# A change to a kernel

A Trainium2 kernel in raw Bass. Each change is traced through the code before it is run; then its result is given, and at the end why.

## The inputs

From the reference program:

~~~python
D_MODEL = 1024
BATCH = 1
SEQ = 256
DEPTH = 2
CTX_LEN = 256
GRID_W = 64
N_MOD = 6
CONV_DIM = 512
CONV_K = 31
MLA_HEADS = 8
Q_LORA = 384
KV_LORA = 256
QK_NOPE = 64
QK_ROPE = 32
V_HEAD = 64
QK_HEAD = QK_NOPE + QK_ROPE
AXIS_PAIRS = QK_ROPE // 4
ROPE_THETA = 10000.0
SOFTMAX_SCALE = 1.0 / math.sqrt(QK_HEAD)
Q_BLOCK = 128
GMLP_DIM = 512
GMLP_GROUPS = 8
GMLP_GROUP_DIM = GMLP_DIM // GMLP_GROUPS
CHUNK = 128
N_BRANCH = 3
COL_Q = 2 * CONV_DIM
COL_KV = COL_Q + Q_LORA
COL_KR = COL_KV + KV_LORA
COL_GM = COL_KR + QK_ROPE
COL_GATE = COL_GM + 2 * GMLP_DIM
IN_DIM = COL_GATE + N_BRANCH * D_MODEL
D_FF = 2816
N_EXPERTS = 8
TOP_K = 2
D_FF_EXPERT = 3584
MOE_BLOCK = 128
N_DENSE_LAYERS = (DEPTH + 1) // 2
N_MOE_LAYERS = DEPTH // 2
RMS_EPS = 1e-6
LN_EPS = 1e-5
kernel_name = "hybrid_conv_mla_gmlp_moe_dit"
~~~

The reference program's inputs, by name, type and shape:

~~~text
x: float32 [1, 256, 1024]
c: float32 [1, 1024]
ctx: float32 [1, 256, 1024]
c_ctx: float32 [1024]
w_mod: float32 [2, 1024, 6144]
b_mod: float32 [2, 6144]
norm_g: float32 [2, 4, 1024]
w_in: float32 [2, 1024, 5792]
b_gate: float32 [2, 3072]
conv_dw: float32 [2, 31, 512]
conv_db: float32 [2, 512]
conv_ln_g: float32 [2, 512]
conv_ln_b: float32 [2, 512]
w_conv_out: float32 [2, 512, 1024]
q_norm_g: float32 [2, 384]
w_uq: float32 [2, 384, 768]
kv_norm_g: float32 [2, 256]
w_ukv: float32 [2, 256, 1024]
w_attn_out: float32 [2, 512, 1024]
gmlp_ln_g: float32 [2, 512]
gmlp_ln_b: float32 [2, 512]
w_spatial: float32 [2, 8, 128, 128]
b_spatial: float32 [2, 8, 128]
w_gmlp_out: float32 [2, 512, 1024]
w_out: float32 [2, 1024, 1024]
ffn_w13: float32 [1, 1024, 5632]
ffn_w2: float32 [1, 2816, 1024]
router_w: float32 [1, 1024, 8]
moe_w13: float32 [1, 8, 1024, 7168]
moe_w2: float32 [1, 8, 3584, 1024]
~~~

## The kernel

This version passes the check below. Parts that the changes do not touch are left out, as marked.

~~~python
from contextlib import ExitStack
import numpy as np
import concourse.bass as bass
from concourse import mybir
F32 = mybir.dt.float32
F32R = mybir.dt.float32r
I32 = mybir.dt.int32
U32 = mybir.dt.uint32
ACT = mybir.ActivationFunctionType
ALU = mybir.AluOpType
AX = mybir.AxisListType
P = 128
D = 1024
KD = D // P
LAT = 256
# ... lines 16 to 27 left out
FF_GROUPS = (8, 8, 6)
EXPERTS = 8
FFE = 3584
SLOTS = 128
# ... lines 32 to 50 left out
NB = 7
HN = FFE // NB
KQ = HN // P
STEPS = []
# ... lines 55 to 72 left out
ECH = KD // 2 * HN
EN = 6 * NB
EN_LAST = len(LAST_CHUNKS)
ESPLIT = 3
BIG = 3
FEW = 64
SMALL_MIN, SMALL_MAX = 5, 10
BLOCKS = BIG + SMALL_MAX
MIXED = 2 * BIG
# ... lines 82 to 88 stand in the diff
    return k - 2 if k < EPRE else k if k < EN - 2 else k + EPRE
ORDER = sorted([(_b * EN + spot(_k) if _b or _k >= EPRE else _k, _b, _k) for _b in range(MIXED + 1) for _k in range(EN)])
# ... lines 91 to 173 left out
def build(nc, A, out):
    with ExitStack() as ctx:
        at = [16512]
        def place(name, shape, dt, where=None):
            size = 4 * int(np.prod(shape[1:]))
            if where is None:
                where = at[0]
                at[0] += (size + 31) // 32 * 32
            return nc.alloc_sbuf_tensor_at(name, shape, dt, offset=where)
        def sem(name):
            return ctx.enter_context(nc.semaphore(name))
        hres = place("hres", [P, KD, TOK], F32)
        par = [place(f"par{L}", [P, NPAR], F32) for L in range(LAYERS)]
        ident = place("ident", [P, P], F32)
# ... lines 188 to 203 left out
        negmax_at = at[0]
# ... lines 205 to 228 left out
        at[0] = gm0
# ... lines 230 to 273 left out
        eraw = [place(f"eraw{i}", [P, ECH], F32, w) for i, w in
# ... lines 275 to 278 left out
        at[0] = ring_a[4] + 4 * ECH
        rc = place("rc", [P, RC], F32)
# ... lines 281 to 287 stand in the diff
        niter_i = place("niter_i", [P, 2], I32)
        assert at[0] <= ah_at, (at[0], ah_at)
        U = rc[:, 0:128]
        tri = rc[:, 128:200].rearrange("p (b c) -> p b c", b=9)
        over24, off24, nth24 = [rc[:, w:w + 24].rearrange("p (r e) -> p r e", r=3) for w in (200, 224, 248)]
        key8, idx8, blk = rc[:, 272:280], rc[:, 280:288], rc[:, 288:288 + BLOCKS]
        at[0] = ring_c[8] + 4 * ECH
        xgf = place("xgf", [P, KD, FEW], F32, at[0])
# ... lines 296 to 306 left out
        rr = place("rr", [P, 2, 8], F32)
# ... lines 308 to 313 stand in the diff
        lim8 = place("lim8", [P, 8], F32)
        row0 = place("row0", [P, 8], F32)
        step8 = place("step8", [P, 8], F32)
# ... lines 317 to 327 left out
        before = place("before", [P, 9], F32)
        assert at[0] <= r0 + 4 * HN, (at[0], r0)
        at[0] = r0 + 4 * HN
# ... lines 331 to 335 left out
        macc_at = at[0]
# ... lines 337 to 339 left out
        of_e = place("of_e", [P, BLOCKS, 8], F32, macc_at + 4096)
        prod2 = place("prod2", [P, 2, BLOCKS, 8], F32, macc_at + 5120)
# ... lines 342 to 347 stand in the diff
        iota = place("iota", [P, SLOTS], F32, wsT_at + 2048)
        iota2 = place("iota2", [P, SLOTS], F32, wsT_at + 2560)
# ... lines 350 to 355 stand in the diff
        def gathered(i):
            return hres[:, i, LAT:TOK]
        ps = [ctx.enter_context(nc.psum_tensor(f"bank{i}", [P, 512], F32)) for i in range(8)]
        acc_bank = ps[0:2]
        STAT, MISC = ps[2], ps[3]
        sc_bank = ps[4:6]
        TB = ps[6]
# ... lines 363 to 368 stand in the diff
        par_landed = sem("par_landed")
# ... lines 370 to 420 left out
        e_lo = sem("e_lo")
# ... lines 422 to 433 left out
        xg_hi = sem("xg_hi")
# ... lines 435 to 442 left out
        y_hi = sem("y_hi")
# ... lines 444 to 451 left out
        rows_dram = [nc.dram_tensor(f"rows{i}", (LAT, 256), F32, kind="Internal").ap() for i in range(4)]
        rows_out = sem("rows_out")
        index_psum = sem("index_psum")
        index_ready = sem("index_ready")
        rows_in = sem("rows_in")
        y_dram = [nc.dram_tensor(f"y_rows{i}", (Y_ROWS // FEW, FEW, 256), F32, kind="Internal").ap() for i in range(4)]
        y_filled = sem("y_filled")
        y_out = sem("y_out")
        ys_out = sem("ys_out")
# ... lines 461 to 466 stand in the diff
        def streams(n):
            return [(0, LAT, 0)] + ([(LAT, TOK, 1)] if n == TOK else [])
# ... lines 469 to 495 left out
        def in_mixed(b):
            def place_of(k):
                m = FIRST_OF[b, k]
                slot, filled = ring_at(m)
                return slot, 16 * filled, N_SMALL[m] + 1
            return place_of
# ... lines 502 to 511 left out
        def _(sp):
# ... lines 513 to 556 left out
            def store_rows(unit, signal):
                for i in range(4):
                    sp.dma_start(y_dram[i][bass.ds(unit, 2)].rearrange("a p n -> (a p) n"),
                                 y32[:, 256 * i:256 * i + 256]).then_inc(signal, 16)
            def store_few(unit, signal):
                for i in range(4):
                    sp.dma_start(y_dram[i][bass.ds(unit, 1)].rearrange("a p n -> (a p) n"),
                                 y32s[FEW * (i % 2):FEW * (i % 2) + FEW, i // 2]).then_inc(signal, 16)
            def expert(b):
                return A["moe"][bass.ds(sp.value_load(ids_i[0:1, b], min_val=0, max_val=EXPERTS - 1), 1)]
            def wait_free(m):
                if m >= SWITCH + SRING:
                    of = m - SRING
                elif m >= SWITCH + RING:
                    sp.wait_ge(e_used, BIG * EN)
                    return
                else:
# ... lines 574 to 580 stand in the diff
            weights_of, known = {0: A["moe"][0:1]}, False
            for m in range(RING, SWITCH + EPRE + SRING):
                b, k = ORDER[m]
                wait_free(m)
                if b and b not in weights_of:
# ... lines 586 to 589 left out
                    col = b // 2 if b % 2 == 0 and b < MIXED else BIG + (b // 2 if b < MIXED else b - BIG)
# ... lines 591 to 593 left out
                if behind % EN == 0 and behind // EN < MIXED:
                    i = behind // EN
                    if i == 0:
                        sp.wait_ge(y_hi, 2)
# ... lines 598 to 604 stand in the diff
            with sp.Fori(0, n_last) as it:
                this, following = expert(bass.ds(it + 2 * BIG, 1)), expert(bass.ds(it + (2 * BIG + 1), 1))
                for c in range(EPRE, EN + EPRE):
                    sp.wait_ge(s_used, it * EN + (N_SMALL[SWITCH] + c + 1))
                    if c == EPRE + Y_AT:
                        sp.wait_ge(ys_hi, it * 2 + 2 * BIG)
# ... lines 611 to 614 left out
            for c in range(EPRE, EN - SRING):
                sp.wait_ge(s_used, n_last * EN + (N_SMALL[SWITCH] + c + 1))
# ... lines 617 to 627 left out
        def _(pool):
# ... lines 629 to 634 left out
            for i in range((MOD_ATT_1 - MOD_GAP) * KD):
# ... lines 636 to 638 left out
                    pool.wait_ge(mod_used, MOD_GAP * KD + i - MOD_B + 1)
# ... lines 640 to 648 stand in the diff
                pool.wait_ge(mod_used, max(i - MOD_A + 1, MOD_ATT_1 * KD))
                fetch_att(i)
            pool.wait_ge(chunk_used, len(CHUNK))
            pool.memset(y32[:], 0.0).then_inc(y_hi, 2)
# ... lines 653 to 659 left out
            for j in range(BLOCKS - 1):
                pool.wait_ge(index_ready, j + 1)
                if j:
                    pool.wait_ge(rows_in, 64 * j)
                rows = SLOTS if j % 2 and j + 1 < MIXED else FEW
                for i in range(4):
# ... lines 666 to 674 stand in the diff
                    for j, dst in ((0, macc[:, t, 256 * i:256 * i + 256]), (1, gathered(4 * t + i))):
                        pool.indirect_dma_start(dst, None, y_dram[i].rearrange("b p n -> (b p) n"),
# ... lines 677 to 680 left out
        def _(pe):
# ... lines 682 to 1086 left out
            pe.matmul(STAT[:, 16:24], ones[:], mask[:, 1, :], start=False, stop=True,
                      skip_group_check=True).then_inc(rank_psum, 1)
            pe.wait_ge(ft_ready, 4)
            def gather():
                for half in range(2):
                    for i in range(4):
                        k = 4 * half + i
                        for t in range(2):
# ... lines 1095 to 1113 stand in the diff
                for k in range(KD):
                    i = e + k // 4
                    if k % 4 == 0:
                        pe.wait_ge(e_lo, i + 1)
                    wh, wl = ehi[i % ESPLIT], elo[i % ESPLIT]
                    cols = slice(k % 4 * HN, (k % 4 + 1) * HN)
                    mm = mm3(acc_bank[which][:, 0:HN], xgh[:, k, :], xgl[:, k, :], wh[:, cols], wl[:, cols],
# ... lines 1121 to 1126 stand in the diff
                mm.then_inc(st_psum, 1)
            idle(acc_bank[1], 4)
# ... lines 1129 to 1136 left out
            def both_halves(bank_, stationary, chunk, k, first, last):
                for h in range(2):
                    cols = slice(k * HN + SHALF * h, k * HN + SHALF * (h + 1))
                    mm = pe.matmul(bank_[FEW * h:FEW * h + FEW, 0:SHALF], stationary, chunk[:, cols], start=first,
                                   stop=last, skip_group_check=True)
                return mm
            def landed(at_):
# ... lines 1144 to 1155 stand in the diff
                for m in range(4):
# ... lines 1157 to 1161 left out
                    for h in range(2):
                        of_half = slice(FEW * h, FEW * h + FEW)
                        pe.matmul(sct_bank[m][h][:, 0:SHALF], STr[of_half, t, :], ylast[of_half, half],
                                  start=True, stop=True, skip_group_check=True).then_inc(sct_psum, 1)
            def turn_hidden(count):
                pe.wait_ge(h_done, count)
# ... lines 1168 to 1170 left out
            def iteration(p):
                b, k = 2 * p, EPRE
# ... lines 1173 to 1183 stand in the diff
                            pe.wait_ge(hT_lo, p * NB + (q + 1))
# ... lines 1185 to 1187 left out
                        pe.wait_ge(e_lo, e + 1)
                        wh, wl = ehi[e % ESPLIT], elo[e % ESPLIT]
                        for i in range(KQ):
                            cols = slice(i * 512, (i + 1) * 512)
# ... lines 1192 to 1208 stand in the diff
                for kind, q, half in steps:
                    if kind == "slots":
                        if steps is LAST_STEPS:
                            pe.wait_ge(*y_taken)
                            pe.wait_ge(s_ready, b + 1)
                            turn_slots()
# ... lines 1215 to 1223 stand in the diff
                            mm = pe.transpose(ps[4][:, i * P:(i + 1) * P], hq[:, i * P:(i + 1) * P], ident[:])
                        mm.then_inc(hT_psum, 1)
                    elif kind == "w2":
                        if half == 0:
                            pe.wait_ge(hT_hi, done + (q + 1))
                        elif q == 0 and steps is LAST_STEPS:
                            pe.wait_ge(st_ready, 1)
                        if q == 0 and half == 0:
                            pe.wait_ge(*y_taken)
                        chunk = landed(own(k))
# ... lines 1234 to 1237 left out
                        k += 1
# ... lines 1239 to 1245 stand in the diff
                                pe.wait_ge(xg_hi, b * 2 + 4)
                            product13_few(which, following, 2 * which, done + q)
                        else:
                            if which == 0:
                                pe.wait_ge(xg_lo, following * 2 + 2)
                            product13(which, following * EN + 2 * which, done + q)
# ... lines 1252 to 1258 stand in the diff
            scatter()
            idle(STAT, 18)
            pe.wait_ge(rdiag_ready, 1)
            for pair in range(4):
                for i in range(2):
                    k = 2 * pair + i
                    for t in range(2):
                        mm = pe.matmul(ps[4 + pair][:, i * LAT + t * P:i * LAT + (t + 1) * P],
                                       macc[:, t, k * P:(k + 1) * P], rdiag[:, t, :], start=True, stop=True,
                                       skip_group_check=True)
                mm.then_inc(mt_psum, 1)
        @block.scalar
        def _(act):
# ... lines 1272 to 1281 left out
            def chain(ins):
                ins.then_inc(act_chain, 1)
                act.wait_ge(act_chain, n.next(act_chain))
# ... lines 1285 to 1552 left out
            def silu(e, count):
                act.wait_ge(e_used, e + 2)
                if count is not None:
                    act.wait_ge(h_done, count)
                nc.scalar.activation(sact[:], acc_bank[0][:, 0:HN], ACT.Silu).then_inc(silu_done, 1)
# ... lines 1558 to 1562 left out
            silu(0, None)
            for c in range(ESPLIT + 1, ESPLIT + EPRE):
# ... lines 1565 to 1573 stand in the diff
                nc.scalar.activation(sact[:, 0:SHALF], acc_bank[0][:, 0:SHALF], ACT.Silu).then_inc(silu_done, 1)
            def iteration(p):
                b, k = 2 * p, EPRE
                for kind, q, half in STEPS:
# ... lines 1578 to 1584 stand in the diff
                            act.wait_ge(y_out, p * 64 + 64)
                            nc.scalar.copy(y32[:, half * 512:half * 512 + 512], (STAT, MISC)[half][:]).then_inc(y_hi, 1)
                        k += 1
                    elif kind in ("a", "g") and q == NB:
                        if kind == "a":
                            silu_few(in_mixed(b + 1)(1), b * NB + q)
                    elif kind in ("a", "g"):
# ... lines 1592 to 1602 stand in the diff
                to_few = callable(following)
                for kind, q, half in steps:
                    if kind == "slots":
                        if steps is LAST_STEPS:
                            copy_slots()
                    elif kind == "turn":
                        act.wait_ge(hT_psum, done + (q + 1))
                        nc.scalar.copy(hTs[q % 2][:], ps[4][:, 0:SHALF].rearrange("p (k s) -> p k s", k=KQ)
                                       ).then_inc(hT_hi, 1)
                    elif kind == "w2":
                        if q == NB - 1:
                            act.wait_ge(s_used, own(k)[2])
                            if steps is STEPS:
                                if stored is not None:
                                    act.wait_ge(ys_out, stored)
                                nc.scalar.copy(y32s[:, half], (STAT, MISC)[half][:, 0:SHALF]).then_inc(ys_hi, 1)
                            else:
                                nc.scalar.copy(ylast[:, half], (STAT, MISC)[half][:, 0:SHALF]).then_inc(y_last, 1)
                        k += 1
                    elif kind in ("a", "g") and q < NB:
                        if kind == "a":
                            silu_few(own(k + 1), done + q)
                        elif q == NB - 1 and steps is STEPS:
                            act.wait_ge(s_used, own(k + 1)[2])
                            if to_few:
# ... lines 1628 to 1633 stand in the diff
                    elif kind == "a":
                        if to_few:
                            silu_few(following(1), done + q)
# ... lines 1637 to 1642 stand in the diff
                        round_e(following, ESPLIT + 3)
            for p in range(BIG):
# ... lines 1645 to 1662 left out
        def _(dve):
# ... lines 1664 to 1673 left out
            def chain(ins):
                ins.then_inc(dve_chain, 1)
                dve.wait_ge(dve_chain, n.next(dve_chain))
# ... lines 1677 to 1965 left out
            def rest_e(p, k):
# ... lines 1967 to 1970 left out
                dve.tensor_tensor(elo[e % ESPLIT][:], eraw[in_mixed(2 * p)(k)[0]][:], ehi[e % ESPLIT][:].bitcast(F32),
                                  ALU.subtract).then_inc(e_lo, 1)
            def rest_gathered(k):
                for half in range(2):
                    dve.wait_ge(xg_hi, k + (half + 1))
                    dve.tensor_tensor(xgl[:, 4 * half:4 * half + 4, :],
                                      ps[6 + half][:].rearrange("p (k s) -> p k s", k=4),
                                      xgh[:, 4 * half:4 * half + 4, :].bitcast(F32), ALU.subtract).then_inc(xg_lo, 1)
            def hidden(e, count):
# ... lines 1980 to 1986 stand in the diff
                return x.rearrange("p (o c) -> p o c", o=1).broadcast_to([P, 2, 8])
# ... lines 1988 to 1997 left out
            dve.tensor_tensor(mask[:], oh1[:], oh2[:], ALU.add).then_inc(mask_ready, 1)
            dve.wait_ge(mask_ready, 1)
            dve.tensor_tensor(ew[:, 0:2].rearrange("p (t o) -> p t o", o=1), top[:, :, 1:2], top[:, :, 0:1],
                              ALU.subtract).then_inc(e_exp, 1)
# ... lines 2002 to 2007 left out
            def each(x, n):
                return x.rearrange("p (o c) -> p o c", o=1).broadcast_to([P, n, 8])
            count8 = STAT[:, 16:24]
            chain(dve.scalar_tensor_tensor(fill[:], count8, 8.0, key8, ALU.mult, ALU.add))
            chain(dve.tensor_tensor(above[:], each(fill[:], 8), fill[:].rearrange("p (e o) -> p e o", o=1).broadcast_to(
# ... lines 2013 to 2019 stand in the diff
            chain(dve.tensor_reduce(before[:], prod9[:], AX.X, ALU.add))
# ... lines 2021 to 2029 left out
            chain(dve.tensor_reduce(ids_f[:], prod2[:, 0], AX.X, ALU.add))
            chain(dve.tensor_copy(ids_i[:], ids_f[:]))
# ... lines 2032 to 2046 stand in the diff
            hidden(2, 1)
            n_last = dve.value_load(niter_i[0:1, 1:2], min_val=SMALL_MIN - BIG - 1, max_val=SMALL_MAX - BIG - 1)
# ... lines 2049 to 2054 left out
                chain(dve.tensor_tensor(ws12[:, 1], ew[:, 2:4], ws12[:, 0], ALU.mult))
            def token_rows():
# ... lines 2057 to 2065 stand in the diff
                chain(dve.tensor_tensor(pos8[:], pos8[:], of_tiles(step8[:]), ALU.mult))
                chain(dve.tensor_tensor(pos8[:], pos8[:], of_tiles(small0[:]), ALU.add))
# ... lines 2068 to 2084 left out
            def add_rows():
                for m in range(4):
                    t, half = m % 2, m // 2
                    for h in range(2):
                        cols = slice(512 * half + SHALF * h, 512 * half + SHALF * (h + 1))
                        dve.wait_ge(sct_psum, 2 * m + h + 1)
# ... lines 2091 to 2110 stand in the diff
                                          hTh[:].bitcast(F32), ALU.subtract).then_inc(hT_lo, 1)
# ... lines 2112 to 2117 left out
                    elif kind in ("a", "g"):
# ... lines 2119 to 2124 stand in the diff
                k = EPRE
                done = b * NB
                to_few = callable(following)
# ... lines 2128 to 2138 stand in the diff
                        if kind == "g":
                            hidden_few(own(k + 1), done + (q + 1))
                            if q == NB - 1 and steps is STEPS and not to_few:
                                rest_gathered(b * 2 + 2)
                                for i in range(ESPLIT):
                                    rest_e(following, i)
                        k += 2
                    elif kind in ("a", "g") and to_few:
                        if kind == "g":
                            hidden_few(following(3), done + (q + 1))
                    elif kind == "a":
                        rest_e(following, ESPLIT)
                        rest_e(following, ESPLIT + 1)
# ... lines 2152 to 2157 stand in the diff
                b = 2 * p + 1
                col = p + 1 if p + 1 < BIG else 2 * BIG
# ... lines 2160 to 2162 left out
            dve.memset(slot_pad[:], 0.0).then_inc(index_ready, BLOCKS)
# ... lines 2164 to 2179 left out
COL_Q = 2 * CONV
COL_KV = COL_Q + 384
# ... lines 2182 to 2191 left out
def dense_chunk(a, key):
    kind, L = key[0], key[1]
    w_in = a["w_in"]
    col = {"kv0": COL_KV, "kv1": COL_KV + P, "q0": COL_Q, "q1": COL_Q + P, "q2": COL_Q + 2 * P}
    if kind in col:
# ... lines 2197 to 2200 left out
    if kind in ("ca", "cg", "gu", "gv"):
        c = {"ca": 0, "cg": CONV, "gu": COL_GM, "gv": COL_GM + CONV}[kind] + key[2] * P
        return tiles(w_in[L, :, c:c + P])
    if kind in ("uk", "uv"):
# ... lines 2205 to 2219 left out
    if kind in ("fa", "fg"):
        c = key[1] * P + (FF if kind == "fg" else 0)
        return tiles(a["ffn_w13"][0, :, c:c + P])
    k0 = sum(FF_GROUPS[:key[1]]) * P
# ... lines 2224 to 2228 left out
    for c, (kind, q, half, p) in enumerate(ECHUNKS):
# ... lines 2230 to 2235 left out
    row, col = (t // 64).astype(np.float32), (t % 64).astype(np.float32)
# ... lines 2237 to 2261 left out
        "iota": np.stack([np.tile(np.arange(1, SLOTS + 1, dtype=np.float32), (P, 1)),
                          np.tile(np.arange(SLOTS, dtype=np.float32) % FEW + 1, (P, 1))]),
# ... lines 2264 to 2280 left out
~~~

## The check

Each version is built for the chip and then run in the instruction-level simulator with its race detector on. The run must end, and the outputs must be finite and agree with the reference within bounds. A version can fail by a data race, a semaphore race, a deadlock, NaN or inf, wrong values, a read of memory that it has not written, or a refusal by the build. The simulator fills memory that was never written with NaN and refuses most reads of bytes that still belong to an earlier tile.

## Change 1, to the kernel above

~~~diff
--- before.py
+++ after.py
@@ -82,7 +82,11 @@
 RING, SRING = 12, 14
 SWITCH = MIXED * EN
 SHALF = 256
-Y_SMALL = SLOTS * (BIG + 1)
+WIDE, MORE = 1, 32
+MQ = 128
+Y_BIG = (2, 4, 7)
+Y_MORE = 6
+Y_SMALL = 9 * FEW
 Y_ROWS = Y_SMALL + FEW * SMALL_MAX
 assert EN % SRING == 0
 def spot(k):
@@ -281,7 +285,7 @@
         hTl = place("hTl", [P, KQ, SLOTS], F32R, ring_a[4] + 4 * ECH)
         at[0] = ring_a[4] + 4 * ECH + 4 * HN
         rw = place("rw", [P, KD, EXPERTS], F32)
-        rrp = place("rrp", [P, 2, BLOCKS], F32)
+        rrp = place("rrp", [P, 2, BLOCKS + 1], F32)
         offb = place("offb", [P, BLOCKS], F32)
         ids_f = place("ids_f", [P, BLOCKS], F32)
         ids_i = place("ids_i", [P, BLOCKS], I32)
@@ -308,6 +312,7 @@
         fill = place("fill", [P, 8], F32)
         rank8 = place("rank8", [P, 8], F32)
         big8 = place("big8", [P, 8], F32)
+        wide8 = place("wide8", [P, 8], F32)
         rest8 = place("rest8", [P, 8], F32)
         n8 = place("n8", [P, 8], F32)
         small0 = place("small0", [P, 8], F32)
@@ -342,6 +347,13 @@
         off32 = place("off32", [P, 4, 8], F32, macc_at + 6144)
         prod9 = place("prod9", [P, 9, 8], F32, macc_at + 6400)
         above = place("above", [P, 8, 8], F32, macc_at + 6912)
+        xgx = place("xgx", [P, KD, MORE], F32, macc_at)
+        xgf2 = place("xgf2", [P, KD, FEW], F32, macc_at + 1024)
+        sact_x = place("sact_x", [P, MQ], F32, macc_at + 3072)
+        hq_x = place("hq_x", [P, MQ], F32, macc_at + 3584)
+        hT_x = place("hT_x", [P, KQ, MORE], F32, macc_at + 4096)
+        y32x = place("y32x", [P, 2, MQ], F32, macc_at + 4608)
+        Sx = place("Sx", [P, 2, MORE], F32, macc_at + 5632)
         assert 4 * BLOCKS * 32 <= 2048 and 4 * 2 * BLOCKS * 8 <= 1024
         S = place("S", [P, 2, SLOTS], F32, wsT_at)
         STr = place("STr", [P, 2, P], F32, wsT_at + 1024)
@@ -350,6 +362,7 @@
         tok_id = place("tok_id", [P, 2], F32, rowmax_at)
         slot_pad = place("slot_pad", [P, 1], F32, negmax_at + 32)
         slot_tok = place("slot_tok", [P, 1], U32, negmax_at)
+        slot_x = place("slot_x", [P, 1], U32, negmax_at + 64)
         assert at[0] <= nc.sbuf_usable_end, at[0]
         def ftok(t, k, nk=1):
             return hres[:, k:k + nk, LAT + t * P:LAT + (t + 1) * P]
@@ -363,6 +376,7 @@
         o_bank = (ps[7], ps[3])
         RB = ps[7]
         lg_bank = (MISC, ps[0])
+        more13, more_y = ps[6], (ps[5], ps[7])
         sct_bank = ((ps[5], ps[6]), (ps[7], ps[4]), (ps[0], ps[1]), (ps[5], ps[6]))
         const_landed = sem("const_landed")
         ones_landed = sem("ones_landed")
@@ -461,6 +475,16 @@
         ys_all_out = sem("ys_all_out")
         rows_ready = sem("rows_ready")
         y_in = sem("y_in")
+        rows_x_in = sem("rows_x_in")
+        gx_psum = sem("gx_psum")
+        xgx_ready = sem("xgx_ready")
+        silu_x_done = sem("silu_x_done")
+        hx_done = sem("hx_done")
+        hTx_psum = sem("hTx_psum")
+        hTx_ready = sem("hTx_ready")
+        yx_hi = sem("yx_hi")
+        yx_out = sem("yx_out")
+        x_used = sem("x_used")
         def p_(L, name, i=0, n=1):
             c = PCOL[name] + i
             return par[L][:, c:c + n]
@@ -574,7 +598,10 @@
                     of = m - RING
                 b, k = ORDER[of]
                 if IS_BIG[of]:
-                    sp.wait_ge(e_lo, b // 2 * EN + k + 1)
+                    if b // 2 == WIDE:
+                        sp.wait_ge(x_used, k + 1)
+                    else:
+                        sp.wait_ge(e_lo, b // 2 * EN + k + 1)
                 else:
                     sp.wait_ge(s_used, N_SMALL[of] + 1)
             sp.wait_ge(y_filled, 64)
@@ -598,7 +625,13 @@
                         store_rows(0, y_out)
                     elif i % 2:
                         sp.wait_ge(y_hi, 2 + i // 2 * 2 + 2)
-                        store_rows(i // 2 * 2 + 2, y_out)
+                        store_rows(Y_BIG[i // 2], y_out)
+                        if i // 2 == WIDE:
+                            sp.wait_ge(yx_hi, 2)
+                            for half in range(2):
+                                for j in range(4):
+                                    sp.dma_start(y_dram[2 * half + j // 2][Y_MORE, 0:MORE, j % 2 * MQ:(j % 2 + 1) * MQ],
+                                                 y32x[MORE * j:MORE * (j + 1), half]).then_inc(yx_out, 16)
                     else:
                         sp.wait_ge(ys_hi, i)
                         store_few(Y_SMALL // FEW + i // 2 - 1, ys_out)
@@ -640,9 +673,9 @@
                 if i == 3 * KD:
                     pool.wait_ge(const_landed, 16 * n_const)
                     for d in y_dram:
-                        pool.dma_start(d[Y_SMALL // FEW:].rearrange("b p n -> p b n"),
+                        pool.dma_start(d[Y_MORE:].rearrange("b p n -> p b n"),
                                        rope[0:FEW].rearrange("p (o n) -> p o n", o=1).broadcast_to(
-                                           [FEW, SMALL_MAX, LAT])).then_inc(y_filled, 16)
+                                           [FEW, Y_ROWS // FEW - Y_MORE, LAT])).then_inc(y_filled, 16)
                 pool.dma_start(mod_b[i % MOD_B][:], A["mod"][MOD_GAP * KD + i]).then_inc(modb_landed[i % MOD_B], 16)
             pool.wait_ge(chunk_used, CHUNK[FIRST_1] + 1)
             for i in range(MOD_ATT_1 * KD, LAYERS * VECS * KD):
@@ -666,9 +699,16 @@
                     pool.indirect_dma_start(gathered(i)[0:rows], None, rows_dram[i],
                                             bass.IndirectOffsetOnAxis(slot_tok[0:rows, 0:1], 0)
                                             ).then_inc(rows_in, 16)
+                if j + 1 == 2 * WIDE:
+                    for i in range(4):
+                        pool.indirect_dma_start(gathered(4 + i)[0:MORE], None, rows_dram[i],
+                                                bass.IndirectOffsetOnAxis(slot_x[0:MORE, 0:1], 0)
+                                                ).then_inc(rows_x_in, 16)
             pool.wait_ge(rows_in, 64 * (BLOCKS - 1))
+            pool.wait_ge(rows_x_in, 64)
             pool.wait_ge(rows_ready, 1)
             pool.wait_ge(y_out, 64 * (BIG + 1))
+            pool.wait_ge(yx_out, 128)
             pool.wait_ge(ys_all_out, 64)
             for t in range(2):
                 for i in range(4):
@@ -1095,19 +1135,38 @@
                             mm = pe.matmul(ps[6 + half][:, i * P:(i + 1) * P], ftok(t, k)[:, 0, :],
                                            S[:, t, :], start=(t == 0), stop=(t == 1), skip_group_check=True)
                     mm.then_inc(g_psum, 1)
-            def index(rows):
+            def index(rows, bank_=ps[6], more=False):
                 for t in range(2):
-                    mm = pe.matmul(ps[6][0:rows, 0:1], S[:, t, 0:rows], tok_id[:, t:t + 1], start=(t == 0),
+                    mm = pe.matmul(bank_[0:rows, 0:1], S[:, t, 0:rows], tok_id[:, t:t + 1], start=(t == 0),
                                    stop=(t == 1), skip_group_check=True)
+                if more:
+                    for t in range(2):
+                        mm = pe.matmul(bank_[0:MORE, 1:2], Sx[:, t, :], tok_id[:, t:t + 1], start=(t == 0),
+                                       stop=(t == 1), skip_group_check=True)
                 mm.then_inc(index_psum, 1)
-            def turn_gathered(rows):
+            def turn_more():
+                pe.wait_ge(rows_x_in, 64)
+                for k in range(KD):
+                    mm = pe.matmul(more_y[0][:, k * MORE:(k + 1) * MORE],
+                                   gathered(4 + k // 2)[:, k % 2 * P:(k % 2 + 1) * P], ident[:, 0:MORE], start=True,
+                                   stop=True, skip_group_check=True)
+                mm.then_inc(gx_psum, 1)
+            def quarters(bank_, at, stationary, chunk, k, first, last):
+                for j in range(4):
+                    mm = pe.matmul(bank_[MORE * j:MORE * (j + 1), at:at + MQ], stationary,
+                                   chunk[:, k * HN + MQ * j:k * HN + MQ * (j + 1)], start=first, stop=last,
+                                   skip_group_check=True)
+                return mm
+            def turn_gathered(rows, bank_=ps[6]):
                 for half in range(2):
                     for i in range(4):
                         k = 4 * half + i
-                        dst = ps[6 + half][:, i * P:(i + 1) * P] if rows == SLOTS else ps[6][:, k * FEW:(k + 1) * FEW]
+                        dst = ps[6 + half][:, i * P:(i + 1) * P] if rows == SLOTS else bank_[:, k * FEW:(k + 1) * FEW]
                         mm = pe.matmul(dst, gathered(k // 2)[:, k % 2 * P:(k % 2 + 1) * P], ident[:, 0:rows], start=True,
                                        stop=True, skip_group_check=True)
                     mm.then_inc(g_psum, 1)
+            def eraw_of(e):
+                return eraw[in_mixed(e // EN * 2)(e % EN)[0]]
             def product13(which, e, count):
                 if count is not None:
                     pe.wait_ge((silu_done, h_done)[which], count)
@@ -1121,6 +1180,16 @@
                              k == 0, k == KD - 1)
                     if k % 4 == 3:
                         mm.then_inc(e_used, 1)
+                    if k % 4 == 3 and e // EN == WIDE:
+                        if k == 3 and which == 0:
+                            pe.wait_ge(xgx_ready, 1)
+                            if e % EN:
+                                pe.wait_ge(hx_done, count - 2 * WIDE * NB)
+                        if k == 3 and which == 1:
+                            pe.wait_ge(silu_x_done, count - 2 * WIDE * NB + 1)
+                        for j in range(k - 3, k + 1):
+                            mm = quarters(more13, MQ * which, xgx[:, j, :], eraw_of(i), j % 4, j == 0, j == KD - 1)
+                        mm.then_inc(x_used, 1)
             def turn_slots():
                 for t in range(2):
                     mm = pe.transpose(MISC[:, t * P:(t + 1) * P], S[:, t, :], ident[:])
@@ -1144,12 +1213,12 @@
                 slot, filled, _ = at_
                 pe.wait_ge(raw_e[slot], filled)
                 return eraw[slot]
-            def product13_few(which, places, k0, count):
+            def product13_few(which, places, k0, count, x=xgf):
                 pe.wait_ge((silu_done, h_done)[which], count)
                 for k in range(KD):
                     if k % 4 == 0:
                         chunk = landed(places(k0 + k // 4))
-                    mm = both_halves(acc_bank[which], xgf[:, k, :], chunk, k % 4, k == 0, k == KD - 1)
+                    mm = both_halves(acc_bank[which], x[:, k, :], chunk, k % 4, k == 0, k == KD - 1)
                     if k % 4 == 3:
                         mm.then_inc(s_used, 1)
             def scatter():
@@ -1173,11 +1242,15 @@
                 for kind, q, half in STEPS:
                     if kind == "gather":
                         pe.wait_ge(rows_in, (b + 1) * 64)
-                        turn_gathered(FEW)
+                        turn_gathered(FEW, ps[4] if p == WIDE else ps[6])
                     elif kind == "index":
                         pe.wait_ge(s_ready, b + 2)
-                        index(FEW)
+                        index(FEW, ps[4] if p == WIDE else ps[6])
                     elif kind == "turn":
+                        if p == WIDE and q == 2:
+                            pe.wait_ge(index_ready, b + 1)
+                        if p == WIDE and q == NB - 2:
+                            pe.wait_ge(xg_hi, b * 2 + 4)
                         turn_hidden(b * NB + (q + 1))
                     elif kind == "w2":
                         if half == 0:
@@ -1192,17 +1265,27 @@
                             mm = mm3((STAT, MISC)[half][:], hTh[:, i, :], hTl[:, i, :], wh[:, cols], wl[:, cols],
                                      q == 0 and i == 0, q == NB - 1 and i == KQ - 1)
                         mm.then_inc(e_used, 1)
+                        if p == WIDE and half == 0:
+                            pe.wait_ge(hx_done, q + 1)
+                            pe.transpose(ps[4][:, 0:MQ], hq_x[:], ident[:]).then_inc(hTx_psum, 1)
+                        elif p == WIDE:
+                            pe.wait_ge(hTx_ready, q + 1)
+                            for h in range(2):
+                                for i in range(KQ):
+                                    mm = quarters(more_y[h], 0, hT_x[:, i, :], eraw_of(e - 1 + h), i, q == 0 and i == 0,
+                                                  q == NB - 1 and i == KQ - 1)
+                                mm.then_inc(x_used, 1)
                         k += 1
                     elif kind in ("a", "g"):
                         which = ("a", "g").index(kind)
                         if q == NB:
                             if which == 0:
                                 pe.wait_ge(xg_hi, b * 2 + 4)
-                            product13_few(which, in_mixed(b + 1), 2 * which, b * NB + q)
+                            product13_few(which, in_mixed(b + 1), 2 * which, b * NB + q, xgf2 if p == WIDE else xgf)
                         else:
                             product13(which, p * EN + k, b * NB + q)
                             k += 2
-            def iteration_few(b, own, following, y_taken, steps):
+            def iteration_few(b, own, following, y_taken, steps, x=xgf):
                 k = EPRE
                 done = b * NB
                 to_few = callable(following)
@@ -1215,9 +1298,11 @@
                     elif kind == "gather":
                         pe.wait_ge(rows_in, (b + 1) * 64)
                         turn_gathered(FEW if to_few else SLOTS)
+                        if not to_few and following == WIDE:
+                            turn_more()
                     elif kind == "index":
                         pe.wait_ge(s_ready, b + 2)
-                        index(FEW if to_few else SLOTS)
+                        index(FEW if to_few else SLOTS, more=not to_few and following == WIDE)
                     elif kind == "turn":
                         pe.wait_ge(h_done, done + (q + 1))
                         for i in range(2):
@@ -1239,7 +1324,7 @@
                     elif kind in ("a", "g"):
                         which = ("a", "g").index(kind)
                         if q < NB:
-                            product13_few(which, own, k, done + q)
+                            product13_few(which, own, k, done + q, x)
                             k += 2
                         elif to_few:
                             if which == 0:
@@ -1252,7 +1337,8 @@
             for p in range(BIG):
                 iteration(p)
                 b = 2 * p + 1
-                iteration_few(b, in_mixed(b), p + 1 if p + 1 < BIG else in_mixed(b + 1), (y_hi, 2 * p + 4), STEPS)
+                iteration_few(b, in_mixed(b), p + 1 if p + 1 < BIG else in_mixed(b + 1), (y_hi, 2 * p + 4), STEPS,
+                              xgf2 if p == WIDE else xgf)
             with pe.Fori(0, n_last) as it:
                 iteration_few(it + MIXED, in_loop(it), in_loop(it, 1), (ys_hi, it * 2 + 2 * BIG), STEPS)
             iteration_few(n_last + MIXED, in_loop(n_last, 0, True), None, (ys_hi, n_last * 2 + 2 * BIG), LAST_STEPS)
@@ -1565,9 +1651,12 @@
                 round_e(0, c)
             act.wait_ge(niter_ready, 1)
             n_last = act.value_load(niter_i[0:1, 1:2], min_val=SMALL_MIN - BIG - 1, max_val=SMALL_MAX - BIG - 1)
-            def copy_few(k):
+            def copy_few(k, x=xgf, bank_=ps[6]):
                 act.wait_ge(g_psum, k + 2)
-                nc.scalar.copy(xgf[:], ps[6][:].rearrange("p (k s) -> p k s", k=KD)).then_inc(xg_hi, 2)
+                nc.scalar.copy(x[:], bank_[:].rearrange("p (k s) -> p k s", k=KD)).then_inc(xg_hi, 2)
+            def silu_more(k):
+                act.wait_ge(x_used, k + 2)
+                nc.scalar.activation(sact_x[:], more13[:, 0:MQ], ACT.Silu).then_inc(silu_x_done, 1)
             def silu_few(at_, count):
                 act.wait_ge(s_used, at_[2])
                 act.wait_ge(h_done, count)
@@ -1578,7 +1667,13 @@
                     if kind == "turn":
                         act.wait_ge(hT_psum, b * NB + (q + 1))
                         nc.scalar.copy(hTh[:], ps[4][:].rearrange("p (k s) -> p k s", k=KQ)).then_inc(hT_hi, 1)
+                    elif kind == "gather" and p == WIDE:
+                        copy_few(b * 2 + 2, xgf2, ps[4])
                     elif kind == "w2":
+                        if p == WIDE and half == 0:
+                            act.wait_ge(hTx_psum, q + 1)
+                            nc.scalar.copy(hT_x[:], ps[4][:, 0:MQ].rearrange("p (k s) -> p k s", k=KQ)
+                                           ).then_inc(hTx_ready, 1)
                         round_e(p, k + ESPLIT)
                         if q == NB - 1:
                             act.wait_ge(e_used, p * EN + k + 1)
@@ -1592,11 +1687,18 @@
                         round_e(p, k + ESPLIT)
                         if kind == "a":
                             silu(p * EN + k, b * NB + q)
-                        elif q == NB - 1:
+                            if p == WIDE:
+                                act.wait_ge(hx_done, q)
+                                silu_more(k)
+                        elif q == NB - 1 and p != WIDE:
                             act.wait_ge(e_used, p * EN + k + 2)
                             copy_few(b * 2 + 2)
                         round_e(p, k + ESPLIT + 1)
                         k += 2
+                if p == WIDE:
+                    for half in range(2):
+                        act.wait_ge(x_used, EN - 1 + half)
+                        nc.scalar.copy(y32x[:, half], more_y[half][:, 0:MQ]).then_inc(yx_hi, 1)
             def iteration_few(b, own, following, stored, steps):
                 k = EPRE
                 done = b * NB
@@ -1628,6 +1730,10 @@
                                 copy_few(b * 2 + 2)
                             else:
                                 copy_gathered(b * 2 + 2)
+                                if following == WIDE:
+                                    act.wait_ge(gx_psum, 1)
+                                    nc.scalar.copy(xgx[:], more_y[0][:, 0:KD * MORE].rearrange("p (k s) -> p k s", k=KD)
+                                                   ).then_inc(xgx_ready, 1)
                                 for i in range(ESPLIT):
                                     round_e(following, i)
                         k += 2
@@ -1637,6 +1743,8 @@
                         else:
                             round_e(following, ESPLIT)
                             silu(following * EN, done + q)
+                            if following == WIDE:
+                                silu_more(0)
                             round_e(following, ESPLIT + 1)
                     elif kind == "g" and not to_few:
                         round_e(following, ESPLIT + 2)
@@ -1980,7 +2088,10 @@
                 dve.wait_ge(e_used, e + 2)
                 dve.wait_ge(silu_done, count)
                 dve.tensor_tensor(hq[:], acc_bank[1][:], sact[:], ALU.mult).then_inc(h_done, 1)
-            def slots_of(x, col, numbers):
+            def slots_of(x, col, numbers, more=False):
+                if more:
+                    for t in range(2):
+                        dve.tensor_scalar(Sx[:, t, :], iota[:, 0:MORE], rrp[:, t, BLOCKS:BLOCKS + 1], None, ALU.is_equal)
                 dve.tensor_scalar(S[:, 0, :], numbers[:], x[:, 0, col], None, ALU.is_equal)
                 dve.tensor_scalar(S[:, 1, :], numbers[:], x[:, 1, col], None, ALU.is_equal).then_inc(s_ready, 1)
             def per_token(x):
@@ -2013,7 +2124,10 @@
                 [P, 8, 8]), ALU.is_gt))
             chain(dve.tensor_reduce(rank8[:], above[:], AX.X, ALU.add))
             chain(dve.tensor_scalar(big8[:], rank8[:], BIG - 0.5, None, ALU.is_lt))
-            chain(dve.scalar_tensor_tensor(rest8[:], big8[:], -128.5, count8, ALU.mult, ALU.add))
+            chain(dve.tensor_scalar(wide8[:], rank8[:], float(WIDE), float(MORE), ALU.is_equal, ALU.mult))
+            chain(dve.scalar_tensor_tensor(lim8[:], big8[:], 128.0, wide8[:], ALU.mult, ALU.add))
+            chain(dve.scalar_tensor_tensor(rest8[:], big8[:], -0.5, count8, ALU.mult, ALU.add))
+            chain(dve.tensor_tensor(rest8[:], rest8[:], lim8[:], ALU.subtract))
             chain(dve.tensor_tensor(valid[:], each(rest8[:], 3), over24, ALU.is_gt))
             chain(dve.tensor_reduce(n8[:], valid[:].rearrange("p r e -> p e r"), AX.X, ALU.add))
             chain(dve.tensor_tensor(prod9[:], tri, each(n8[:], 9), ALU.mult))
@@ -2032,15 +2146,16 @@
             dve.tensor_scalar(niter_i[:, 1:2], before[:, 8:9], BIG + 1.0, None, ALU.subtract).then_inc(niter_ready, 1)
             dve.wait_ge(niter_ready, 1)
             chain(dve.memset(off32[:, 0], 0.0))
-            chain(dve.scalar_tensor_tensor(off32[:, 1:4], each(big8[:], 3), 128.0, off24, ALU.mult, ALU.add))
+            chain(dve.tensor_tensor(off32[:, 1:4], each(lim8[:], 3), off24, ALU.add))
             chain(dve.tensor_tensor(prod[:], choose[:], off32[:].rearrange("p (o r) e -> p o (r e)", o=1).broadcast_to(
                 [P, BLOCKS, 32]), ALU.mult))
             chain(dve.tensor_reduce(offb[:], prod[:], AX.X, ALU.add))
             chain(dve.tensor_tensor(prod2[:], of_e[:].rearrange("p (o b) e -> p o b e", o=1).broadcast_to([P, 2, BLOCKS, 8]),
                                     rr[:].rearrange("p t (o e) -> p t o e", o=1).broadcast_to([P, 2, BLOCKS, 8]),
                                     ALU.mult))
-            chain(dve.tensor_reduce(rrp[:], prod2[:], AX.X, ALU.add))
-            chain(dve.tensor_tensor(rrp[:], rrp[:], offb[:].rearrange("p (o b) -> p o b", o=1).broadcast_to(
+            chain(dve.tensor_reduce(rrp[:, :, 0:BLOCKS], prod2[:], AX.X, ALU.add))
+            chain(dve.tensor_scalar(rrp[:, :, BLOCKS], rrp[:, :, WIDE], float(SLOTS), None, ALU.subtract))
+            chain(dve.tensor_tensor(rrp[:, :, 0:BLOCKS], rrp[:, :, 0:BLOCKS], offb[:].rearrange("p (o b) -> p o b", o=1).broadcast_to(
                 [P, 2, BLOCKS]), ALU.subtract))
             rest_e(0, ESPLIT)
             rest_e(0, ESPLIT + 1)
@@ -2057,9 +2172,10 @@
                 def of_tiles(x):
                     return x.rearrange("p (o e) -> p o e", o=1).broadcast_to([P, 2, 8])
                 chain(dve.tensor_scalar(small0[:], before[:, 0:8], float(FEW), float(Y_SMALL - 1), ALU.mult, ALU.add))
-                chain(dve.tensor_scalar(lim8[:], big8[:], 128.0, None, ALU.mult))
                 chain(dve.tensor_tensor(small0[:], small0[:], lim8[:], ALU.subtract))
                 chain(dve.tensor_scalar(row0[:], rank8[:], 128.0, 127.0, ALU.mult, ALU.add))
+                chain(dve.tensor_scalar(step8[:], rank8[:], WIDE + 0.5, float(FEW), ALU.is_gt, ALU.mult))
+                chain(dve.tensor_tensor(row0[:], row0[:], step8[:], ALU.add))
                 chain(dve.tensor_tensor(step8[:], row0[:], small0[:], ALU.subtract))
                 chain(dve.tensor_scalar(ends[:], before[:, 8:9], float(FEW), float(Y_SMALL - FEW), ALU.mult, ALU.add))
                 chain(dve.tensor_tensor(pos8[:], of_tiles(lim8[:]), rr[:], ALU.is_ge))
@@ -2091,20 +2207,26 @@
                         ins = dve.scalar_tensor_tensor(macc[:, t, cols], sct_bank[m][h][:, 0:SHALF], w_late[:, t:t + 1],
                                                        macc[:, t, cols], ALU.mult, ALU.add)
                     ins.then_inc(sct_done, 1)
+            def hidden_more(q, k):
+                dve.wait_ge(x_used, k + 2)
+                dve.wait_ge(silu_x_done, q + 1)
+                dve.tensor_tensor(hq_x[:], more13[:, MQ:2 * MQ], sact_x[:], ALU.mult).then_inc(hx_done, 1)
             def hidden_few(at_, count):
                 dve.wait_ge(s_used, at_[2])
                 dve.wait_ge(silu_done, count)
                 dve.tensor_tensor(hq[:, 0:SHALF], acc_bank[1][:, 0:SHALF], sact[:, 0:SHALF], ALU.mult).then_inc(h_done, 1)
-            def take_index(b, rows):
+            def take_index(b, rows, bank_=ps[6], more=False):
                 dve.wait_ge(index_psum, b + 1)
-                dve.tensor_copy(slot_tok[0:rows], ps[6][0:rows, 0:1]).then_inc(index_ready, 1)
+                if more:
+                    dve.tensor_copy(slot_x[0:MORE], bank_[0:MORE, 1:2])
+                dve.tensor_copy(slot_tok[0:rows], bank_[0:rows, 0:1]).then_inc(index_ready, 1)
             def iteration(p):
                 b, k = 2 * p, EPRE
                 for kind, q, half in STEPS:
                     if kind == "slots":
                         slots_of(rrp, slice(BIG + p, BIG + p + 1), iota2)
                     elif kind == "index":
-                        take_index(b, FEW)
+                        take_index(b, FEW, ps[4] if p == WIDE else ps[6])
                     elif kind == "turn":
                         dve.wait_ge(hT_hi, b * NB + (q + 1))
                         dve.tensor_tensor(hTl[:], ps[4][:].rearrange("p (k s) -> p k s", s=P),
@@ -2119,6 +2241,8 @@
                         rest_e(p, k + ESPLIT)
                         if kind == "g":
                             hidden(p * EN + k, b * NB + (q + 1))
+                            if p == WIDE:
+                                hidden_more(q, k)
                         rest_e(p, k + ESPLIT + 1)
                         k += 2
             def iteration_few(b, own, following, col, steps):
@@ -2128,11 +2252,11 @@
                 for kind, q, half in steps:
                     if kind == "slots":
                         if steps is STEPS:
-                            slots_of(rrp, col, iota2 if to_few else iota)
+                            slots_of(rrp, col, iota2 if to_few else iota, not to_few and following == WIDE)
                     elif kind == "combine":
                         combine_rows()
                     elif kind == "index":
-                        take_index(b, FEW if to_few else SLOTS)
+                        take_index(b, FEW if to_few else SLOTS, more=not to_few and following == WIDE)
                     elif kind == "w2":
                         k += 1
                     elif kind in ("a", "g") and q < NB:
@@ -2152,6 +2276,8 @@
                     elif kind == "g":
                         rest_e(following, ESPLIT + 2)
                         hidden(following * EN + 2, done + (q + 1))
+                        if following == WIDE:
+                            hidden_more(0, 2)
                         rest_e(following, ESPLIT + 3)
             for p in range(BIG):
                 iteration(p)
~~~

### Trace

1. Hunks in order.
- Constants: `WIDE, MORE = 1, 32`, `MQ`, `Y_BIG`, `Y_MORE`, and `Y_SMALL` becomes 576.
- Buffers: `rrp` gains a column. `wide8` is new. Seven tiles (`xgx`, `xgf2`, `sact_x`, `hq_x`, `hT_x`, `y32x`, `Sx`) lie over `macc`. `slot_x` is at `negmax_at + 64`.
- Banks and semaphores: ps[6] is `more13`, ps[5] and ps[7] are `more_y`. There are ten new semaphores.
- SP: pass 1 frees eraw by `x_used`, stores go to `Y_BIG`, and eight stores of `y32x` are added.
- Pool: a wider fill, a gather by `slot_x`, and two waits.
- PE: `index`, `turn_more`, `quarters`, extra work in `product13` and w2, and index/gather moved to ps[4] in pass 1.
- ACT: `silu_more`, `xgf2`, copies to `hT_x`, `xgx` and `y32x`.
- DVE: `Sx`, `lim8` moved earlier, row arithmetic, `hidden_more`, `slot_x`.

2. Do the overlaid tiles collide? xgx is 8·32·4 = 1024 bytes at 0. xgf2 is 2048 at 1024, ending at 3072. sact_x ends at 3584, hq_x at 4096, hT_x (4·32·4 = 512) at 4608, y32x at 5632 and Sx at 5888. They are disjoint. Sx overlaps prod2 (5120 to 5952), which the same DVE has consumed before `rrp` feeds Sx. The final Pool gathers into macc wait for `yx_out` 128 and `ys_all_out` 64; the last x work precedes the stores of `y32x`, and the last reads of xgf2, in the small block after pass 1, precede the stores behind `ys_all_out`. The neighbours of `slot_x` are in left-out lines.

3. Row arithmetic. Rank 0: 127+r starts at 128, unit 2. Rank 1: 255+r starts at 256, unit 4, and r = 129 gives 384, unit 6. Rank 2: 383+64+r starts at 448, unit 7. Small blocks start at 576, since small0 subtracts lim8. The fill covers 19−6 = 13 units from unit 6, and SP waits `y_filled` 64 before the mixed stores. `rrp[..., BLOCKS]` subtracts 128 from a column whose offb is 0, so ranks 129 to 160 match iota 1 to 32. These agree.

4. Does the y32x layout match the DRAM target? `quarters` puts slot s, columns 128j on, at partition 32j+s. The store sends partitions 32j to piece `2*half + j//2`, columns `j % 2 * MQ`. Column 512·half+128·j is right. 8 stores × 16 = 128. Each output starts at 0, 32, 64 or 96, a legal column tile.

5. `has_written` in ps[6]: the a group lies in columns 0:128, the g group in 128:256. By the Trainium skill's PSUM page a first matmul clears the bits of the bank in its quadrants, not data. The a group is complete when g starts, so nothing accumulating is lost. Bank conflicts: g waits `silu_x_done`, and the next a waits `hx_done`. Both engine reads are closed.

6. Does `x_used` count right? a and g give 4 per q, and w2 half 1 gives 2, so 6·7 = 42 = EN. `silu_more(0)` waits 2, `hidden_more(0, 2)` waits 4, and the y32x copies wait 41 and 42. SP frees chunk k at k+1, which matches if the chunks run in k order.

7. New gather: Pool at j = 1 writes `gathered(4+i)[0:32]` after index_ready 2, hence after PE's first `gather()` read ftok. Rows 32 and up hold older finite data multiplied by zeros of ident. `turn_more` waits rows_x_in 64. `xgx_ready` is waited before the first quarters, so ps[5] is free later.

8. Where do w2(q) and g(q+1) stand? STEPS is left out, but `spot` fixes the chunk order: next prelude (k<4) at EN−2 to EN+1, and this block's last two chunks at EN+2 and EN+3. So a(7), g(7) come before w2(6). Prelude a0, g0 takes k = 0 to 3, STEPS begins at `k = EPRE`, and middle chunks keep spot k. The pipeline that fits is a(q+1), g(q+1), w2(q): a1 = 4,5; g1 = 6,7; w2(0) = 8,9; a6 = 34,35; g6 = 36,37; w2(5) = 38,39; w2(6) = 40,41.

9. With that order, is hq_x protected? It is a single buffer. Its writer is `hidden_more(q, k)`: `dve.wait_ge(x_used, k + 2)`, `dve.wait_ge(silu_x_done, q + 1)`, then it writes hq_x. Its reader is PE at w2 half 0: `pe.wait_ge(hx_done, q + 1)` and `pe.transpose(ps[4][:, 0:MQ], hq_x[:], ident[:])`.
First trip: the prelude gives hx_done 1 with hq_x = hidden 0. PE runs a1 (waits hx_done 1) and g1 (waits silu_x_done 2), so x_used is 8. DVE at g, q = 1, k = 6 passes x_used 8 and silu_x_done 2 and overwrites hq_x with hidden 1. PE meanwhile is in w2(0): it runs the split products of chunk 8, waits hx_done 1, already met, then transposes hq_x.

10. Does anything else hold DVE back? `hidden` waits e_used for g1 and silu_done, both before w2(0). `rest_e(p, 9)` follows ACT's rounding, whose three-deep ring needs about e_used 7 of this pass, also earlier. No DVE line waits `hTx_psum` or `hTx_ready`. The normal hq escapes because "turn" is a separate step that reads it before hidden q+1 can be reached. The x transpose sits in w2 instead. So the write and the read of hq_x are unordered, and the likely timing puts hidden 1 under w2(0). The same happens at q = 3 (w2(3) against hidden 4) and at w2(5) against hidden 6. Only w2(6) is safe, since no `hidden_more(7)` exists.

11. Other places. hT_x: ACT overwrites after the next hTx_psum, which PE raises after its previous quarters. ps[4]: turn(q+1) follows `hTx_ready` in PE order. Index and gather in ps[4] are guarded at turns 2 and 5; their exact position is in left-out lines. SP waiting yx_hi needs only chunks already loaded before w2(6), so no cycle appears. eraw: PE reads after e_lo, and SP overwrites after x_used.

12. Weighing: row layout, counts and banks close. The open fault is hq_x, single-buffered with no wait from PE's transpose back to DVE. It would also give wrong values, but the race detector should meet the unordered access first. The doubt is that STEPS is unseen and its order is inferred from `spot`. The forecast is a data race on hq_x in pass 1.

Verdict before the run: it fails with a data race (chance of passing: 35 in 100).

### Result

The version failed with a data race.

~~~text
RaceCondition: Single-core race (core 0)
WRITE(hq_x_228) without proper synchronization with prior op READ(hq_x_228) which is PE instruction #7630, but this WRITE is only synchronized with PE instructions through #7617.
Prior Instruction I-12249 :  PE Matmult wait:S[hx_done]>=1 out=[dt.float32@bank4_set:[[512, 128], [1, 128]]] in=[dt.float32@ident_52_set:[[128, 128], [1, 128]], dt.float32@hq_x_228_set:[[128, 128], [1, 128]]] start_tensor_calc=True stop_tensor_calc=True is_transpose=True tile_size=(128, 128) tile_position=(0, 0)  update:S[hTx_psum]++1
Current Instruction I-21420 : DVE TensorTensor wait:S[silu_x_done]>=2 out=[dt.float32@hq_x_228_set:[[128, 128], [1, 128]]] in=[dt.float32@bank6_set+128:[[512, 128], [1, 128]], dt.float32@sact_x_227_set:[[128, 128], [1, 128]]] op=AluOpType.mult  update:S[hx_done]++1
~~~

## Trying a fix

Steps 9 and 10 of the trace found this fault. The DVE write with `silu_x_done` >= 2 is `hidden_more(1, 6)`; PE #7630, waiting `hx_done` >= 1, is the transpose of hidden 0 in w2(0). DVE's waits order it only through PE #7617. The repair tried here lets DVE wait for the previous `hTx_psum`.

~~~diff
--- before.py
+++ after.py
@@ -2211,4 +2211,6 @@
                 dve.wait_ge(x_used, k + 2)
                 dve.wait_ge(silu_x_done, q + 1)
+                if q:
+                    dve.wait_ge(hTx_psum, q)
                 dve.tensor_tensor(hq_x[:], more13[:, MQ:2 * MQ], sact_x[:], ALU.mult).then_inc(hx_done, 1)
             def hidden_few(at_, count):
~~~

Transpose q - 1 raises `hTx_psum` to q, so `hidden_more(q, k)` writes only after that read; transpose q waits for the new `hx_done`, so the count cannot run ahead. The risk is a cycle: PE must reach w2 half 0 without DVE's next work. Its chunk was split before `hidden_more`, and `index` likely stands after that transpose, but STEPS is left out. A second fault hidden behind this race is the other doubt. Chance of passing: 66 in 100.

The patched version passed the check.

The pass confirms that `dve.wait_ge(hTx_psum, q)` orders each rewrite of `hq_x` behind the previous transpose, in the simulator and without a deadlock; the patched version was not run on a chip. It cures the fault. It gives up an overlap: `hidden_more(q, k)`, and the `rest_e` behind it, can no longer run before that transpose is done. The forecast's place for `index` was a guess at left-out lines, marked as likely.

## Why change 1 failed

A single buffer that one compute engine reads and another rewrites may be rewritten only after a wait, or a barrier, that covers its last read. Both of DVE's old waits in `hidden_more` are met by work up to g(q + 1), while PE reads hidden q later, in w2. Before the change there was no such buffer; the ordinary `hq` has its own "turn" step. The rule comes from the race message and the code. The Trainium skill's page "Trainium Architecture — The Big Picture" calls unsynchronised concurrent access to the same memory a real hazard, so a chip could transpose hidden 1 for hidden 0 (not run).

The trace in hindsight. Step 9 decided it: its first unordered pair, w2 of q = 0 against `hidden_more` of q = 1, is the message's pair. Recounted, these hold: `x_used` reaches 8 after g(1) and 42 over the pass; `prod2` ends at 5952; the fill covers 13 units. Step 8 inferred STEPS and EPRE from `spot`; the message confirms that g(1) can run ahead of w2 of q = 0. Step 10's account of why `hq` escapes, and step 11's guards for index and gather in ps[4], also rest on the unseen order. The patched version leaves row layout, buffers, banks and ps[4] as they were and adds only a wait, so its pass settles those doubts for the simulator.

To carry over. When a side computation is threaded into a software pipeline, check for each reused buffer that the next write is ordered, directly or through other waits, after the completion of the last read of the old contents. Here the producer ran one step ahead, and its waits ended before that read.
